# A change to a kernel

A Trainium2 kernel in raw Bass. Each change is traced through the code before it is run; then its result is given, and at the end why.

## The inputs

From the reference program:

~~~python
D_MODEL = 2048
BATCH = 1
SEQ = 256
DEPTH = 1
CHUNK = 64
N_META = 16
LEFT_PAD = CHUNK - N_META
Q_BLOCK = 128
MLA_HEADS = 16
Q_LORA = 512
KV_LORA = 512
QK_NOPE = 128
QK_ROPE = 64
V_HEAD = 128
MLA_WIDTH = MLA_HEADS * V_HEAD
MLA_SCALE = (QK_NOPE + QK_ROPE) ** -0.5
RET_HEADS = 8
RET_DK = 256
RET_DV = 256
RET_WIDTH = RET_HEADS * RET_DV
ROPE_BASE = 10000.0
IN_SIZES = (Q_LORA, KV_LORA, QK_ROPE, RET_HEADS * RET_DK, RET_HEADS * RET_DK, RET_WIDTH, RET_WIDTH, D_MODEL, D_MODEL)
IN_WIDTH = sum(IN_SIZES)
N_GROUPS = 4
EXPERTS_PER_GROUP = 8
N_EXPERTS = N_GROUPS * EXPERTS_PER_GROUP
TOP_K = 2
D_FF_EXPERT = 512
MOE_BLOCK = 128
ALPHA = (2.0 * DEPTH) ** 0.25
BETA = (8.0 * DEPTH) ** -0.25
LN_EPS = 1e-5
kernel_name = 'hybrid_mla_retention_hmoe_deepnorm'
_drawn_inputs = setup_inputs
def setup_inputs(seed: int = 0) -> dict:
    key = jax.random.key(seed)
    ks = jax.random.split(key, 24)
    f32 = jnp.float32
    def nrm(k, shape, scale):
        return jax.random.normal(k, shape, f32) * scale
    return {
        'x': nrm(ks[0], (BATCH, SEQ, D_MODEL), 1.0),
        'meta': nrm(ks[1], (N_META, D_MODEL), 1.0),
        'ln_in_g': 1.0 + nrm(ks[2], (D_MODEL,), 0.02),
        'ln_in_b': nrm(ks[3], (D_MODEL,), 0.02),
        'w_in': nrm(ks[4], (DEPTH, D_MODEL, IN_WIDTH), D_MODEL ** -0.5),
        'w_uq': nrm(ks[5], (DEPTH, Q_LORA, MLA_HEADS * (QK_NOPE + QK_ROPE)), Q_LORA ** -0.5),
        'w_ukv': nrm(ks[6], (DEPTH, KV_LORA, MLA_HEADS * (QK_NOPE + V_HEAD)), KV_LORA ** -0.5),
        'cq_g': 1.0 + nrm(ks[7], (DEPTH, Q_LORA), 0.02),
        'ckv_g': 1.0 + nrm(ks[8], (DEPTH, KV_LORA), 0.02),
        'ret_gn_g': 1.0 + nrm(ks[9], (DEPTH, RET_WIDTH), 0.02),
        'w_pa': nrm(ks[10], (DEPTH, MLA_WIDTH, D_MODEL), BETA * MLA_WIDTH ** -0.5),
        'w_pb': nrm(ks[11], (DEPTH, RET_WIDTH, D_MODEL), BETA * RET_WIDTH ** -0.5),
        'w_out': nrm(ks[12], (DEPTH, D_MODEL, D_MODEL), BETA * D_MODEL ** -0.5),
        'ln1_g': 1.0 + nrm(ks[13], (DEPTH, D_MODEL), 0.02),
        'ln1_b': nrm(ks[14], (DEPTH, D_MODEL), 0.02),
        'w_group': nrm(ks[15], (DEPTH, D_MODEL, N_GROUPS), D_MODEL ** -0.5),
        'b_group': nrm(ks[16], (DEPTH, N_GROUPS), 0.01),
        'w_expert': nrm(ks[17], (DEPTH, D_MODEL, N_EXPERTS), D_MODEL ** -0.5),
        'b_expert': nrm(ks[18], (DEPTH, N_EXPERTS), 0.01),
        'w1': nrm(ks[19], (DEPTH, N_EXPERTS, D_MODEL, D_FF_EXPERT), D_MODEL ** -0.5),
        'w3': nrm(ks[20], (DEPTH, N_EXPERTS, D_MODEL, D_FF_EXPERT), D_MODEL ** -0.5),
        'w2': nrm(ks[21], (DEPTH, N_EXPERTS, D_FF_EXPERT, D_MODEL), BETA * D_FF_EXPERT ** -0.5),
        'ln2_g': 1.0 + nrm(ks[22], (DEPTH, D_MODEL), 0.02),
        'ln2_b': nrm(ks[23], (DEPTH, D_MODEL), 0.02),
    }
def setup_inputs(seed=0):
    import zlib
    import numpy as np
    out = dict(_drawn_inputs(seed))
    spreads = {}
    factors = {'w_uq': 2.671,
     'cq_g': 8.0,
     'ckv_g': 8.0,
     'ret_gn_g': 32.166,
     'b_expert': 16.603,
     'ln2_g': 22.495,
     'ln2_b': 22.981,
     'b_group': 40.806}
    for name, (base, spread) in spreads.items():
        noise = np.random.default_rng([zlib.crc32(name.encode()), seed]).standard_normal(out[name].shape)
        drawn = base * np.exp(spread * noise) if base else spread * noise
        out[name] = __import__('jax').numpy.asarray(drawn.astype(out[name].dtype))
    for name, factor in factors.items():
        out[name] = (out[name] * factor).astype(out[name].dtype)
    return out
~~~

## The kernel

This version passes the check below. Parts that the changes do not touch are left out, as marked.

~~~python
from contextlib import ExitStack
import concourse.bass as bass
from concourse import mybir
F32 = mybir.dt.float32
F32R = mybir.dt.float32r
I32 = mybir.dt.int32
U32 = mybir.dt.uint32
ALU = mybir.AluOpType
ACT = mybir.ActivationFunctionType
AXX = mybir.AxisListType.X
P = 128
D_MODEL = 2048
KD = D_MODEL // P
N_META = 16
SEQ = 256
TT = SEQ // P
LT = N_META + SEQ
# ... lines 18 to 20 left out
H_MLA, NOPE, ROPE, VH = 16, 128, 64, 128
RANK = 512
KR = RANK // P
MLA_SCALE = (NOPE + ROPE) ** -0.5
MLA_PAIRS = H_MLA // 2
H_RET, DK = 8, 256
RET_PAIRS = H_RET // 2
C_CQ, C_CKV, C_KR = 0, 512, 1024
# ... lines 29 to 38 left out
U = 2048
# ... lines 40 to 42 left out
N_CKV = 0
N_CQ = N_CKV + 4
N_KR = N_CQ + 4
N_KV = N_KR + 1
N_Q = N_KV + MLA_PAIRS
# ... lines 48 to 53 left out
def need(eng, sem, value):
    if not isinstance(value, int) or value > 0:
        eng.wait_ge(sem, value)
class Chain:
    def __init__(self, eng, sem):
        self.eng, self.sem, self.count, self.shift = eng, sem, 0, 0
    def after(self, ins):
        ins.then_inc(self.sem, 1)
# ... lines 62 to 68 left out
def moe_trunk(nc, ins, out):
# ... lines 70 to 78 left out
    def sem(name):
        return ctx.enter_context(nc.semaphore(name))
    with ctx:
        raw1 = place("raw1", [P, RING1, U], 0)
        wl = place("wl", [P, RING1, U], 0, F32R)
        wh = place("wh", [P, RING1, U], 65536, F32R)
# ... lines 85 to 107 left out
        SEEN = [(t, slice(64 * c, 64 * (c + 1)), KT0 * t, KT0 * t + (KT0, KT1)[t] - 64 * (1 - c))
# ... lines 109 to 115 left out
        cos_a = place("cos_a", [P, LT], 201728)
        sin_a = place("sin_a", [P, LT], 202816)
# ... lines 118 to 134 left out
        ident = place("ident", [P, P], K0)
        rot = place("rot", [P, P], K0 + 512)
        ones = place("ones", [P, P], K0 + 1024)
        cos_b = place("cos_b", [P, LT], K0 + 1536)
        sin_b = place("sin_b", [P, LT], K0 + 2624)
        kr = place("kr", [P, 2, LT], K0 + 3712)
        lngb = place("lngb", [P, 2, KD], K0 + 6336)
        lng, lnb = lngb[:, 0, :], lngb[:, 1, :]
        cg = place("cg", [P, 2, KR], K0 + 6464)
        gng = place("gng", [P, KD], K0 + 6496)
# ... lines 145 to 152 left out
        gap = place("gap", [P, 1], K0 + 7072 + 512)
        grow = place("grow", [2 * KD, P], K0 + 7072)
        nmu0 = place("nmu0", [P, TT], K0 + 7776)
        negm = place("negm", [P, TT + 1], K0 + 7872)
        nmr = place("nmr", [P, TT + 1], K0 + 7904)
        rs0 = place("rs0", [P, TT], K0 + 7840)
# ... lines 159 to 165 stand in the diff
        s_wh = sem("s_wh")
        s_wl = sem("s_wl")
        s_wused = sem("s_wused")
        s_half = sem("s_half")
        s_var = sem("s_var")
# ... lines 171 to 190 left out
        s_gc0 = sem("s_gc0")
# ... lines 192 to 222 left out
        s_mth = sem("s_mth")
        s_mtl = sem("s_mtl")
        w_in, w_uq, w_ukv = ins["w_in"][0], ins["w_uq"][0], ins["w_ukv"][0]
        w_pa, w_pb, w_out = ins["w_pa"][0], ins["w_pb"][0], ins["w_out"][0]
        def rows(w, u, c0, width=512):
# ... lines 228 to 240 stand in the diff
        SCRATCH_ROWS = 2 * SEQ
        OUTSIDE = 4 * SCRATCH_ROWS
        raw2 = place("raw2", [P, RING2, U], 0)
        wl2 = place("wl2", [P, RING2, U], 0, F32R)
        wh2 = place("wh2", [P, HELD, U], 65536, F32R)
# ... lines 246 to 287 left out
        before = place("before", [P, P], K0 + 3072)
# ... lines 289 to 366 left out
        def sync_experts(sp):
            def load(turn, x, src):
                n = 24 * turn + x if isinstance(turn, int) else None
                if n is not None and n < RING2:
                    if n < 4:
                        sp.wait_ge(s_ob, 2 * RET_PAIRS + 1)
                    else:
                        sp.wait_ge(s_wused, N_UNITS)
                else:
                    if n == RING2:
                        sp.wait_ge(s_h1, TT)
                        sp.wait_ge(s_lg, 1)
                        sp.dma_start(ln2g[:, :], ins["ln2_g"].broadcast_to([P, D_MODEL])).then_inc(s_ln2, 16)
                    done(sp, turn, x - RING2)
                sp.dma_start(unit_view(raw2, slot2(x)) if len(src.shape) == 3 else raw2[:, slot2(x), :],
                             src).then_inc(s_raw2[slot2(x)], 16)
# ... lines 383 to 412 left out
            sp.dma_start(ln2b[:, :], ins["ln2_b"].broadcast_to([P, D_MODEL])).then_inc(s_ln2b, 16)
# ... lines 414 to 419 left out
        def stage_constants(pool):
            pool.wait_ge(s_m, 9)
            for dst, src in ((ln1g[:, :], ins["ln1_g"].broadcast_to([P, D_MODEL])),
# ... lines 423 to 429 left out
                pool.dma_start(dst, src).then_inc(s_c2, 16)
# ... lines 431 to 454 left out
        def scalar_experts(act):
            def hi(turn, x):
                if x % 24 in XR:
                    return
                act.wait_ge(s_raw2[slot2(x)], landed2(turn, x))
                if isinstance(turn, int) and 24 * turn + x < HELD:
                    act.wait_ge(s_wused, N_UNITS)
                else:
                    done(act, turn, x - HELD)
                nc.scalar.activation(wh2[:, x % HELD, :], raw2[:, slot2(x), :], ACT.Copy).then_inc(s_wh2, 1)
            def gathered(g, par, q, bank=None):
                act.wait_ge(s_gt, 8 * g + q + 1)
                nc.scalar.activation(xg[:, par, 2 * q:2 * q + 2, :, :],
                                     ps[:, bank or 7 - q % 2, :].rearrange("p (k a c) -> p k a c", k=2, a=2),
                                     ACT.Copy).then_inc(s_xg, 1)
            def copy_up(turn, x, j, v):
                done(act, turn, x)
                need(act, s_hm, j)
                nc.scalar.activation(ab[:, v, :], ps[:, v, :], ACT.Copy).then_inc((s_ac, s_bc)[v], 1)
# ... lines 474 to 476 left out
            def outputs(turn, x, j, par, before_):
                done(act, turn, x)
                need(act, s_scat[par], 16 * before_)
                nc.scalar.activation(yall[0:SLOTS, par, :].rearrange("p (b c) -> p b c", b=4), ps[0:SLOTS, 2:6, :],
                                     ACT.Copy, scale=wsc[0:SLOTS, par:par + 1]).then_inc(s_yc, 1)
# ... lines 482 to 518 left out
            def weights_exp():
                for n in range(2):
                    act.wait_ge(s_r1, n + 1)
                    dst = eg if n == 0 else ex
                    nc.scalar.activation(dst[:, :, :], dst[:, :, :], ACT.Exp).then_inc(s_r2, 1)
            hi(0, 0)
            hi(0, 1)
            for t in range(TT):
                act.wait_ge(s_h1, t + 1)
                nc.scalar.activation(xh1[:, t, :, :], mrg[:, t, :].rearrange("q (p k) -> q k p", k=KD),
                                     ACT.Copy).then_inc(s_xh1, 1)
# ... lines 530 to 544 left out
        def vector_experts(dve, own):
# ... lines 546 to 560 left out
            def stream_rest(t):
                dve.wait_ge(s_xh1, t + 1)
                nc.vector.tensor_tensor(xl1[:, t, :, :], mrg[:, t, :].rearrange("q (p k) -> q k p", k=KD),
                                        xh1[:, t, :, :].bitcast(F32), ALU.subtract).then_inc(s_xl1, 1)
            def lo(turn, x):
                if x % 24 in XR:
                    return
                dve.wait_ge(s_wh2, split_units(turn, x) + 1)
                nc.vector.tensor_tensor(wl2[:, slot2(x), :], raw2[:, slot2(x), :], wh2[:, x % HELD, :].bitcast(F32),
                                        ALU.subtract).then_inc(s_wl2, 1)
# ... lines 571 to 621 left out
            def combine_weights():
                own.after(nc.vector.tensor_reduce(rs[:, 2:4], gl, AXX, ALU.max))
                nc.vector.tensor_tensor(eg[:, :, :], gl, b3(rs[:, 2:4], G), ALU.subtract).then_inc(s_r1, 1)
# ... lines 625 to 630 left out
                nc.vector.tensor_tensor(ex[:, :, 1], rs[:, 12:14], rs[:, 14:16], ALU.subtract).then_inc(s_r1, 1)
# ... lines 632 to 661 left out
            def hidden(j, par, before_):
# ... lines 663 to 675 left out
                nc.vector.tensor_tensor(hx[:, :, SLOTS:2 * SLOTS], hv[:, :, :], hx[:, :, 0:SLOTS].bitcast(F32),
                                        ALU.subtract).then_inc(s_hxl, 1)
# ... lines 678 to 764 left out
        def tensor_experts(pe, turn_stream, logits):
# ... lines 766 to 799 left out
            def unit(turn, x, pairs_, start, stop):
# ... lines 801 to 806 left out
                for i, (o, s, c) in enumerate(pairs_):
                    st, sp_ = (start and (i == 0 or not one)), (stop and (i == 3 or not one))
                    if raw:
                        m = nc.tensor.matmul(o, s.bitcast(F32), raw2[:, slot2(x), c:c + 512], start=st, stop=sp_,
                                             skip_group_check=True)
                    else:
                        nc.tensor.matmul(o, s, wh2[:, x % HELD, c:c + 512], start=st, stop=False, skip_group_check=True)
                        m = nc.tensor.matmul(o, s, wl2[:, slot2(x), c:c + 512], start=False, stop=sp_,
                                             skip_group_check=True)
# ... lines 816 to 821 left out
            def mix(turn, j, a, *waits):
# ... lines 823 to 832 left out
                for t in range(TT):
                    m = nc.tensor.matmul(ps[:, 7, 0:2], pd[:, t, a, :], wdc[:, t, a, :], start=t == 0, stop=t == 1,
                                         skip_group_check=True)
                m.then_inc(s_hm, 1)
            def pair(turn, par, first=False, early=False):
                for x in body(first):
# ... lines 839 to 854 left out
                    if early and k == 8:
                        pe.wait_ge(s_mxr, 1)
                        nc.tensor.transpose(ps[0:1, 5, 0:P], rs[:, 18:19], ident[:, :]).then_inc(s_mxt, 1)
# ... lines 858 to 862 left out
                    if k == 8:
                        need(pe, s_bc, j)
                    if k == 12:
                        pe.wait_ge(s_ac, j + 1)
                    if k == 16:
                        pe.wait_ge(s_hxl, j + 1)
                        need(pe, s_ye[1], turn)
# ... lines 870 to 913 left out
            more = pe.value_load(nxi[0:1, 0:1], min_val=0, max_val=ROUNDS - 1)
            with pe.If(more > 0):
                with pe.Fori(0, more) as r:
                    one_round(PAIRS * (r + 1))
        block = ctx.enter_context(nc.Block())
# ... lines 919 to 925 stand in the diff
            def load(n, turn, dst, src):
                need(sp, s_wused, n - RING1 + 1 + 4 * turn if n >= RING1 or not isinstance(turn, int) or turn else 0)
                sp.dma_start(dst, src).then_inc(s_raw[n % RING1], 16)
            def job(n, turn, w, c0):
                for u in range(4):
                    load(n + u, turn, unit_view(raw1, (n + u) % RING1), rows(w, u, c0))
# ... lines 932 to 938 stand in the diff
            need(sp, s_wused, N_KR - RING1 + 1)
            kr_dst = raw1[:, N_KR % RING1, :].rearrange("p (k n) -> p k n", k=KD)
            kr_src = w_in[:, C_KR:C_KR + ROPE].rearrange("(k p) n -> p k n", p=P)
            sp.dma_start(kr_dst[:, :, 0:ROPE], kr_src).then_inc(s_raw[N_KR % RING1], 16)
            sp.dma_start(kr_dst[:, :, ROPE:2 * ROPE], kr_src).then_inc(s_raw[N_KR % RING1], 16)
            for g in range(MLA_PAIRS):
                load(N_KV + g, 0, unit_view(raw1, (N_KV + g) % RING1), rows(w_ukv, 0, 512 * g))
            for g in range(MLA_PAIRS):
                n = N_Q + g
                sp.wait_ge(s_wused, n - RING1 + 1)
                dst = unit_view(raw1, n % RING1, 384)
                src = rows(w_uq, 0, 384 * g, 384)
                head = NOPE + ROPE
                for to, at, width in ((0, 0, head), (head + ROPE, head, NOPE), (head, head + NOPE, ROPE)):
                    sp.dma_start(dst[:, :, to:to + width], src[:, :, at:at + width]).then_inc(s_raw[n % RING1], 16)
            with sp.Fori(1, 4 + 1) as i:
                job(N_GA, i - 1, w_in, C_GA + 512 * i - 512)
            with sp.Fori(1, 4 + 1) as i:
                job(N_PA, i - 1, w_pa, 512 * i - 512)
            sp.wait_ge(s_oa, H_MLA + 1)
            sp.dma_start(decay[:, :, :], ins["decay"]).then_inc(s_dec, 16)
            sp.dma_start(decay_m[:, :, :], ins["decay_m"]).then_inc(s_dec, 16)
            with sp.Fori(1, RET_PAIRS + 1) as i:
                for j, c in enumerate((C_RK, C_RQ, C_RV, C_RG)):
                    job(N_RET + 4 * j, 4 * (i - 1), w_in, c + 512 * i - 512)
            with sp.Fori(1, 4 + 1) as i:
                job(N_GB, 2 * (i - 1), w_in, C_GB + 512 * i - 512)
                job(N_GB + 4, 2 * (i - 1), w_pb, 512 * i - 512)
            sp.wait_ge(s_wused, N_GB + 28)
            sp.wait_ge(s_gst, 16)
            for j in range(4):
                c = slice(512 * j, 512 * (j + 1))
                sp.dma_start(xr[:, :, c], ins["x"][0, :, c].rearrange("(t p) n -> p t n", p=P)).then_inc(s_rx[j], 16)
                for v in range(2):
                    sp.dma_start(gr[:, v, c], gscr[v:v + 1, c].broadcast_to([P, 512])).then_inc(s_rx[j], 16)
                job(N_OUT, j, w_out, 512 * j)
            sync_experts(sp)
        @block.scalar
        def _(act):
            def hi(n, turn=0):
                landed = 16 * (n // RING1 + 1 + turn + more_loads(n))
                act.wait_ge(s_raw[n % RING1], landed)
                need(act, s_wused, n - RING1 + 1 + 4 * turn if n >= RING1 else 0)
                c = 4 * unit_width(n)
                nc.scalar.activation(wh[:, n % RING1, 0:c], raw1[:, n % RING1, 0:c], ACT.Copy).then_inc(s_wh, 1)
            def affine(b):
                act.wait_ge(s_tr, b + 1)
                need(act, s_hl, b - 3)
                nc.scalar.activation(ht_tmp[:, b % 4, :], ps[:, b % 4, 0:LT], ACT.Identity, bias=lnb[:, b:b + 1],
                                     scale=lng[:, b:b + 1]).then_inc(s_hv, 1)
            def latents(j, last):
                act.wait_ge(s_wused, last + 1)
                b = LAT_BANK[j]
                c = LAT_C0[j]
                nc.scalar.activation(clat[:, j, :, c:LT], ps[:, b:b + 4, c:LT], ACT.Copy)
# ... lines 994 to 998 left out
            def latent_hi(j, count):
                act.wait_ge(s_cn, KR * count)
                c = LAT_C0[j]
                nc.scalar.activation((cqh, ckh)[j][:, :, c:LT], csq[:, j, :, c:LT], ACT.Copy).then_inc(s_ch, 1)
            def key_copy(g):
                act.wait_ge(s_wused, N_KV + g + 1)
                b = 4 * (g % 2)
                nc.scalar.activation(kn[:, 2 * g:2 * g + 2, :], ps[:, b:b + 2, 0:LT], ACT.Copy).then_inc(s_kc, 1)
            def query_copy(g):
                act.wait_ge(s_wused, N_Q + g + 1)
                b = 2 * (g % 4)
                nc.scalar.activation(qro[:, 2 * g + 1, :], ps[:, b + 1, 0:SEQ], ACT.Copy).then_inc(s_qc, 1)
                nc.scalar.activation(qn[:, 2 * g:2 * g + 2, :], ps[:, b, :].rearrange("p (a q) -> p a q", a=2),
                                     ACT.Copy).then_inc(s_qc, 1)
            def softmax(h):
                act.wait_ge(s_mx, h + 1)
                need(act, s_pt, h - 1)
                for t, r, c0, c1 in SEEN:
                    e = nc.scalar.activation(prob[r, h % 2, c0:c1], ps[r, 4 + h % 2, c0:c1], ACT.Exp,
# ... lines 1018 to 1020 left out
            def transposed(h):
                act.wait_ge(s_pt, h + 1)
                need(act, s_pv, h - 1)
                nc.scalar.activation(pt[:, h % 2, :], ps[:, 4 + h % 2, 0:3 * P], ACT.Copy)
                nc.scalar.activation(ptm[0:N_META, h % 2, :], ps[0:N_META, 6 + h % 2, SEQ:2 * SEQ],
                                     ACT.Copy).then_inc(s_ptc, 1)
            def sigmoid_a(c):
                act.wait_ge(s_wused, N_GA + 4 * (c + 1))
                b = 2 * (c % 2)
                nc.scalar.activation(mrg[:, :, 512 * c:512 * (c + 1)], ps[:, b:b + 2, :], ACT.Sigmoid).then_inc(s_g, 1)
            act.wait_ge(s_half, 1)
            nc.scalar.activation(marks[:, 6:7], half[:, 0:1], ACT.Identity).then_inc(s_tab, 1)
# ... lines 1033 to 1046 stand in the diff
                if n == N_CQ + 1:
                    root(1, 1)
                if n == N_KR:
                    latents(0, N_KR - 1)
                if n == N_KV:
                    act.wait_ge(s_wused, N_KR + 1)
                    nc.scalar.activation(krt[:, :], ps[:, 4, 0:LT], ACT.Copy).then_inc(s_krc, 1)
                    root(0, 2)
                if N_KV < n <= N_Q:
# ... lines 1056 to 1062 stand in the diff
                if n == N_CQ + 2:
                    latent_hi(1, 1)
                if n == N_KV + 1:
                    latent_hi(0, 2)
            for i in range(H_MLA + 2):
                if i == 0:
                    query_copy(MLA_PAIRS - 1)
                hi(N_GA + i + 2)
# ... lines 1071 to 1076 left out
            for n in range(N_PA + 2, N_RET):
                hi(n + 2)
            act.wait_ge(s_zero, 1)
            def values(g, x):
                act.wait_ge(s_task, 10 * g + x + 1)
                if x < 2:
                    nc.scalar.activation(vn[:, x, :], ps[:, 6 + x, :], ACT.Copy).then_inc(s_vn, 1)
                else:
                    nc.scalar.activation(vnm[0:N_META, :], ps[0:N_META, 6, :], ACT.Copy).then_inc(s_vn, 1)
            def ret_gate(g):
                act.wait_ge(s_wused, N_RET + 16 * (g + 1))
                nc.scalar.activation(sil[:, :, :], ps[:, 0:2, :], ACT.Sigmoid).then_inc(s_sig, 1)
            def retention(turn, first=False):
                for k in range(16):
                    hi(N_RET + k + 2, 4 * turn)
                    if k == 12:
                        act.wait_ge(s_wused, N_RET + 12 + 16 * turn)
                        act.wait_ge(s_rqr, turn + 1)
                        nc.scalar.activation(vt[:, :, :], ps[:, 2:6, 0:LT], ACT.Copy).then_inc(s_vt, 1)
# ... lines 1096 to 1099 left out
            def gates(turn, first=False):
                for k in range(8):
# ... lines 1102 to 1104 left out
                    hi(N_GB + k + 2, 2 * turn)
                    if k == 4:
                        act.wait_ge(s_wused, N_GB + 4 + 8 * turn)
# ... lines 1108 to 1115 left out
            for b in range(KD):
                act.wait_ge(s_mt, b + 1)
                nc.scalar.activation(oth[:, b, :], ps[:, b % 8, 0:SEQ], ACT.Copy).then_inc(s_mth, 1)
            def turned(j):
                act.wait_ge(s_yt, j + 1)
                act.wait_ge(s_rd, 4)
                nc.scalar.activation(yt[:, 4 * j:4 * j + 4, :],
                                     ps[:, 2 * j:2 * j + 2, :].rearrange("p b (k q) -> p (b k) q", k=2),
                                     ACT.Copy).then_inc(s_ytc, 1)
            for k in range(14):
                hi(N_OUT + k + 2)
            for j in range(4):
                turned(j)
            scalar_experts(act)
        @block.vector
        def _(dve):
            own = Chain(dve, s_dve)
            def lo(n, turn=0):
                dve.wait_ge(s_wh, n + 1 + 4 * turn)
                c = 4 * unit_width(n)
                nc.vector.tensor_tensor(wl[:, n % RING1, 0:c], raw1[:, n % RING1, 0:c],
                                        wh[:, n % RING1, 0:c].bitcast(F32), ALU.subtract).then_inc(s_wl, 1)
# ... lines 1138 to 1149 left out
                nc.vector.tensor_scalar_mul(negm[0:r, t:t + 1], mv[0:r, t, 0:1], -1.0)
                nc.vector.tensor_scalar_add(var[0:r, t:t + 1], mv[0:r, t, 1:2], EPS).then_inc(s_var, 1)
            for tile in tiles:
                moments(*tile)
            dve.wait_ge(s_rstd, 3)
            for c in range(2):
# ... lines 1156 to 1171 stand in the diff
                c = LAT_C0[j]
                nc.vector.tensor_scalar(crs[:, j, c:LT], ps[:, SS_BANK[j], c:LT], 1.0 / RANK, EPS, ALU.mult,
                                        ALU.add).then_inc(s_sv, 1)
            def scale_latents(j, count):
                dve.wait_ge(s_sq, count)
                c = LAT_C0[j]
                own.after(nc.vector.reciprocal(crs[:, j, c:LT], crs[:, j, c:LT]))
                for b in range(KR):
                    nc.vector.scalar_tensor_tensor(csq[:, j, b, c:LT], clat[:, j, b, c:LT], cg[:, j, b:b + 1],
                                                   crs[:, j, c:LT], ALU.mult, ALU.mult).then_inc(s_cn, 1)
            def latent_lo(j, count):
# ... lines 1183 to 1185 left out
                nc.vector.tensor_tensor(l[:, :, c:LT], csq[:, j, :, c:LT], h[:, :, c:LT].bitcast(F32),
                                        ALU.subtract).then_inc(s_cl, 1)
            def rotary_key():
                dve.wait_ge(s_krot, 1)
                own.after(nc.vector.tensor_tensor(krt2[:, :], ps[:, 7, 0:LT], sin_a[:, :], ALU.mult))
                own.after(nc.vector.tensor_tensor(krt[:, :], krt[:, :], cos_a[:, :], ALU.mult))
                for a in range(2):
                    r = slice(ROPE * a, ROPE * (a + 1))
                    k = nc.vector.tensor_tensor(kr[r, a, :], krt[r, :], krt2[r, :], ALU.add)
                k.then_inc(s_kr, 1)
            def value_copy(g):
                dve.wait_ge(s_wused, N_KV + g + 1)
# ... lines 1198 to 1200 left out
            def rotary_queries(g):
                dve.wait_ge(s_rotd, g + 1)
                b = 2 * (g % 4) + 1
                raw, dst = qro[:, 2 * g + 1, :], qro[:, 2 * g, :]
                nc.vector.tensor_tensor(dst, ps[:, b, SEQ:2 * SEQ], sin_a[:, X0:LT], ALU.mult)
                own.after(nc.vector.tensor_tensor(raw, raw, cos_a[:, X0:LT], ALU.mult))
                nc.vector.tensor_tensor(dst, dst, raw, ALU.add).then_inc(s_qr, 1)
            def maxima(h):
                dve.wait_ge(s_sc, h + 1)
                need(dve, s_ex, h - 1)
                for t, r, c0, c1 in SEEN:
                    m = nc.vector.tensor_reduce(amax[r, h % 2, t:t + 1], ps[r, 4 + h % 2, c0:c1], AXX, ALU.max)
                own.after(m)
                nc.vector.tensor_scalar_mul(amax[:, h % 2, :], amax[:, h % 2, :], -MLA_SCALE).then_inc(s_mx, 1)
            def probabilities(h):
                dve.wait_ge(s_ex, h + 1)
                own.after(nc.vector.reciprocal(asum[:, h % 2, :], asum[:, h % 2, :]))
                for t, (c0, c1) in enumerate(((0, KT0), (KT0, KT0 + KT1))):
                    s = nc.vector.tensor_scalar_mul(prob[:, h % 2, c0:c1], prob[:, h % 2, c0:c1],
                                                    asum[:, h % 2, t:t + 1])
                s.then_inc(s_pn, 1)
            def store_head(h):
                dve.wait_ge(s_pv, h + 1)
                src = ps[:, 6 + h % 2, 0:SEQ]
                own.after(nc.vector.tensor_scalar_mul(oth[:, h, :], src, 1.0))
                nc.vector.tensor_tensor(otl[:, h, :], src, oth[:, h, :].bitcast(F32), ALU.subtract).then_inc(s_oa, 1)
            def merge_a(c):
                dve.wait_ge(s_wused, N_PA + 4 * (c + 1))
                dve.wait_ge(s_g, c + 2)
                b, dst = 2 * (c % 2), mrg[:, :, 512 * c:512 * (c + 1)]
                nc.vector.tensor_tensor(dst, ps[:, b:b + 2, :], dst, ALU.mult).then_inc(s_m, 1)
            for n in range(N_GA):
                if n == N_CQ + 1:
# ... lines 1234 to 1237 left out
                if N_KV < n <= N_Q:
                    value_copy(n - N_KV - 1)
                if n >= N_Q + 2:
                    rotary_queries(n - N_Q - 2)
                lo(n + 2)
                if n < 2:
                    for b in range(4 * n + 8, 4 * n + 12):
                        split_input(b)
                if n == 2:
                    nc.vector.tensor_copy(rs0[:, :], rstd[:, 0:TT])
                    nc.vector.tensor_scalar_mul(nmu0[:, :], mv[:, 0:TT, 0], -1.0)
                    nc.vector.memset(kr[:, :, :], 0.0)
                if n == 3:
# ... lines 1251 to 1256 stand in the diff
                    latent_lo(1, 1)
                if n == N_KV:
                    scale_latents(0, 2)
                if n == N_KV + 1:
                    latent_lo(0, 2)
            for i in range(H_MLA + 3):
                if i < 2:
                    rotary_queries(MLA_PAIRS - 2 + i)
                if i >= 3:
                    store_head(i - 3)
                if i < H_MLA + 2:
                    lo(N_GA + i + 2)
# ... lines 1269 to 1273 left out
            for n in range(N_PA + 2, N_RET):
                lo(n + 2)
# ... lines 1276 to 1278 left out
            def merge_b(turn):
                dve.wait_ge(s_wused, N_GB + 8 * (turn + 1))
                dst = mrg[:, :, bass.ds(512 * turn, 512)]
                own.after(nc.vector.tensor_tensor(gtmp[:, :, :], ps[:, 2:4, :], gate[:, :, :], ALU.mult))
                nc.vector.tensor_tensor(dst, dst, gtmp[:, :, :], ALU.add).then_inc(s_m, 1)
            def gates(turn, first=False):
                for k in range(8):
                    lo(N_GB + k + 2, 2 * turn)
# ... lines 1287 to 1291 left out
            def rope(dst, banks, width, c0, done):
                x1, x2 = banks
                cb = cos_b[:, c0:LT].unsqueeze(1).broadcast_to([P, 2, width])
                sb_ = sin_b[:, c0:LT].unsqueeze(1).broadcast_to([P, 2, width])
                ta, tb = rope_t[:, 0, :, 0:width], rope_t[:, 1, :, 0:width]
                nc.vector.tensor_tensor(ta, x2, sb_, ALU.mult)
                own.after(nc.vector.tensor_tensor(dst[:, :, 0, :], x1, cb, ALU.mult))
                nc.vector.tensor_tensor(dst[:, :, 0, :], dst[:, :, 0, :], ta, ALU.subtract)
                nc.vector.tensor_tensor(tb, x1, sb_, ALU.mult)
                own.after(nc.vector.tensor_tensor(dst[:, :, 1, :], x2, cb, ALU.mult))
                nc.vector.tensor_tensor(dst[:, :, 1, :], dst[:, :, 1, :], tb, ALU.add).then_inc(done, 1)
# ... lines 1303 to 1334 left out
            def store_retained(g, a):
# ... lines 1336 to 1343 left out
                nc.vector.tensor_tensor(otl[:, blk, :], obt[:, :, :], oth[:, blk, :].bitcast(F32),
                                        ALU.subtract).then_inc(s_ob, 1)
# ... lines 1346 to 1360 left out
            def retention(turn, first=False):
                for k in range(16):
# ... lines 1363 to 1365 left out
                    if k == 4:
                        dve.wait_ge(s_wused, N_RET + 4 + 16 * turn)
# ... lines 1368 to 1372 left out
                    if k == 8:
                        dve.wait_ge(s_wused, N_RET + 8 + 16 * turn)
# ... lines 1375 to 1387 left out
            for b in range(KD):
                dve.wait_ge(s_mth, b + 1)
                nc.vector.tensor_tensor(otl[:, b, :], ps[:, b % 8, 0:SEQ], oth[:, b, :].bitcast(F32),
                                        ALU.subtract).then_inc(s_mtl, 1)
            def residual(j):
                dve.wait_ge(s_rx[j], 48)
                c = slice(512 * j, 512 * (j + 1))
# ... lines 1395 to 1403 left out
            def copy_out(j):
                dve.wait_ge(s_wused, N_OUT + 4 * (j + 1))
                c = slice(512 * j, 512 * (j + 1))
# ... lines 1407 to 1423 left out
            for k in range(14):
                lo(N_OUT + k + 2)
# ... lines 1426 to 1431 left out
                if k == 6:
                    dve.wait_ge(s_wsp, 1)
                    nc.vector.tensor_copy(wsumb[:, :, :], ps[:, 7, 0:2 * (N_GROUPS + N_EXP)].rearrange(
                        "p (a n) -> p a n", a=2)).then_inc(s_wsc, 1)
            copy_out(3)
# ... lines 1437 to 1452 stand in the diff
                inverse_roots(2 * i + 5, 2, 4)
            stage_constants(pool)
            inverse_roots(2 * RET_PAIRS + 4, 0, 4)
            pool_experts(pool)
# ... lines 1457 to 1465 stand in the diff
                        c = 512 * k + P * b
                        for j, (w, s) in enumerate(((wh, hth), (wh, htl), (wl, hth))):
                            m = nc.tensor.matmul(ps[:, bank, col:col + width], w[:, n % RING1, c:c + P],
# ... lines 1469 to 1475 stand in the diff
                for k in range(4):
                    if k and between:
                        between(4 * u + k - 1)
                    for t in range(TT):
                        c = c0 + P * t
                        for j, (s, w) in enumerate(((sh, wh), (sh, wl), (sl, wh))):
                            m = nc.tensor.matmul(ps[:, bank + t, :], s[:, 4 * u + k, c:c + P],
                                                 w[:, n % RING1, 512 * k:512 * (k + 1)],
                                                 start=u == 0 and k == 0 and j == 0,
                                                 stop=u == 3 and k == 3 and j == 2, skip_group_check=True)
                m.then_inc(s_wused, 1)
            def turn_input(b):
                turn_first(b)
                turn_second(b)
            def turn_first(b):
                need(pe, s_hv, b - 3)
                nc.tensor.transpose(ps[:, b % 4, 0:X0], xme[:, P * b:P * (b + 1)], ident[0:N_META, 0:N_META])
                nc.tensor.transpose(ps[:, b % 4, X0:X1], xin[:, 0, P * b:P * (b + 1)], ident[:, :])
            def turn_second(b):
                pe.wait_ge(s_xn, 1 if b < KD // 2 else 2)
                nc.tensor.transpose(ps[:, b % 4, X1:LT], xin[:, 1, P * b:P * (b + 1)], ident[:, :]).then_inc(s_tr, 1)
            def square_sums(j, count):
                pe.wait_ge(s_lat, count)
                for b in range(KR):
# ... lines 1500 to 1505 stand in the diff
            pe.wait_ge(s_xa, 2)
            for b in range(4):
# ... lines 1508 to 1527 stand in the diff
                                         start=k == 0 and j == 0, stop=k == KD - 1 and j == 2)
            m.then_inc(s_wused, 1)
            square_sums(0, 2)
            pe.wait_ge(s_krc, 1)
            nc.tensor.matmul(ps[:, 7, 0:LT], rot[:, :], krt[:, :], start=True, stop=True).then_inc(s_krot, 1)
            def keys(g):
                n = N_KV + g
                pe.wait_ge(s_wl, n + 1)
                need(pe, s_kc, g - 1)
                if g == 1:
                    pe.wait_ge(s_sv, 2)
                for a in range(2):
                    for k in range(4):
                        c = 512 * k + 256 * a
                        for j, (w, s) in enumerate(((wh, ckh), (wh, ckl), (wl, ckh))):
                            nc.tensor.matmul(ps[:, 4 * (g % 2) + a, 0:LT], w[:, n % RING1, c:c + NOPE], s[:, k, :],
                                             start=k == 0 and j == 0, stop=k == 3 and j == 2)
            def values(g):
                n, bank = N_KV + g, 4 * (g % 2) + 2
                need(pe, s_vc, g - 1)
                if g == 1:
                    pe.wait_ge(s_kr, 1)
                w4 = [w[:, n % RING1, :].rearrange("p (k a c) -> p k a c", k=4, a=2) for w in (wh, wl)]
                for r, b, col, c, opens in ((P, 0, 0, X0, True), (P, 0, 2 * VH, X1, False), (N_META, 1, 0, 0, True)):
                    for k in range(4):
                        for j, (s, w) in enumerate(((ckh, w4[0]), (ckh, w4[1]), (ckl, w4[0]))):
                            m = nc.tensor.matmul(ps[0:r, bank + b, col:col + 2 * VH], s[:, k, c:c + r],
                                                 w[:, k, :, NOPE:NOPE + VH],
                                                 start=opens and k == 0 and j == 0, stop=k == 3 and j == 2,
                                                 skip_group_check=True)
                m.then_inc(s_wused, 1)
            def queries(g):
                n, bank = N_Q + g, 2 * (g % 4)
                pe.wait_ge(s_wl, n + 1)
                if g < 4:
                    pe.wait_ge(s_kc, MLA_PAIRS - 1 + g // 2)
                    pe.wait_ge(s_vc, MLA_PAIRS - 1 + g // 2)
# ... lines 1565 to 1567 left out
                for b, col, opens, part in ((0, 0, True, 0), (0, SEQ, False, 2), (1, 0, True, 1)):
                    for k in range(4):
                        c = 384 * k + P * part
                        for j, (w, s) in enumerate(((wh, cqh), (wh, cql), (wl, cqh))):
                            m = nc.tensor.matmul(ps[:, bank + b, col:col + SEQ], w[:, n % RING1, c:c + P], s[:, k, X0:LT],
                                                 start=opens and k == 0 and j == 0, stop=k == 3 and j == 2,
                                                 skip_group_check=True)
                m.then_inc(s_wused, 1)
            def rotate(g):
                pe.wait_ge(s_qc, 2 * g + 1)
                nc.tensor.matmul(ps[:, 2 * (g % 4) + 1, SEQ:2 * SEQ], rot[:, :], qro[:, 2 * g + 1, :], start=True,
                                 stop=True, skip_group_check=True).then_inc(s_rotd, 1)
            def attend(h):
                g, a = divmod(h, 2)
                pe.wait_ge(s_qc, 2 * g + 2)
                pe.wait_ge(s_qr, g + 1 if h > 1 else MLA_PAIRS - 1)
                need(pe, s_ptc, h - 1)
                for t, (c0, kt) in enumerate(((0, KT0), (KT0, KT1))):
# ... lines 1586 to 1590 left out
            def turn_probs(h):
                pe.wait_ge(s_pn, h + 1)
                if h < 2:
                    pe.wait_ge(s_qr, MLA_PAIRS)
# ... lines 1595 to 1602 left out
            def weigh(h):
# ... lines 1604 to 1609 left out
                nc.tensor.matmul(o[:, P:SEQ], vx[:, 1, v], pt[:, h % 2, SEQ:3 * P], start=False, stop=True,
                                 skip_group_check=True).then_inc(s_pv, 1)
# ... lines 1612 to 1668 left out
            def ret_values(g, x):
                r, c0, bank = ((P, X0, 6), (P, X1, 7), (N_META, 0, 6))[x]
# ... lines 1671 to 1697 left out
            def retain(g, a):
                pe.wait_ge(s_std, 3 * g + 3)
                v = slice(DK * a, DK * (a + 1))
                for t in range(TT):
                    o = ps[:, 6 + a, DK * t:DK * (t + 1)]
                    nc.tensor.matmul(o, stm[:, a, P * t:P * (t + 1)], vnm[:, v], start=True, stop=False,
                                     skip_group_check=True)
                    m = nc.tensor.matmul(o, st[:, a, P * t:P * (t + 1)], vn[:, 0, v], start=False, stop=t == 0,
                                         skip_group_check=True)
                m = nc.tensor.matmul(o, st[:, a, 2 * P:3 * P], vn[:, 1, v], start=False, stop=True,
                                     skip_group_check=True)
# ... lines 1709 to 1727 left out
            def retention(turn, first=False):
                for k in range(16):
# ... lines 1730 to 1740 left out
                    elif k < 8:
                        t_unit(n, 4 * turn, u, [(0, 0, True), (0, SEQ, False), (1, 0, True), (1, SEQ, False)],
                               c0=X0, width=SEQ)
# ... lines 1744 to 1776 left out
            for j in range(4):
# ... lines 1778 to 1780 left out
                for u in range(4):
                    n = N_OUT + 4 * j + u
                    pe.wait_ge(s_wl, n + 1)
# ... lines 1784 to 1790 left out
                    m.then_inc(s_wused, 1)
# ... lines 1792 to 1799 left out
def tables(np):
# ... lines 1801 to 1808 left out
    out["cos_a"], out["sin_a"] = np.tile(c, (4, 1)), np.tile(s, (4, 1))
    out["cos_b"], out["sin_b"] = angles(DK)
    rot = np.zeros((P, P), f)
# ... lines 1812 to 1857 left out
~~~

## The check

Each version is built for the chip and then run in the instruction-level simulator with its race detector on. The run must end, and the outputs must be finite and agree with the reference within bounds. A version can fail by a data race, a semaphore race, a deadlock, NaN or inf, wrong values, a read of memory that it has not written, or a refusal by the build. The simulator fills memory that was never written with NaN and refuses most reads of bytes that still belong to an earlier tile.

## Change 1, to the kernel above

~~~diff
--- before.py
+++ after.py
@@ -159,7 +159,11 @@
         xr = place("xr", [P, TT, D_MODEL], 98304)
         gr = place("gr", [P, 2, D_MODEL], 114688)
         ps = ctx.enter_context(nc.psum_tensor("ps", [P, 8, 512], F32))
+        s_ident = sem("s_ident")
         s_const = sem("s_const")
+        s_late = sem("s_late")
+        s_wh0 = sem("s_wh0")
+        s_wl0 = sem("s_wl0")
         s_x = [sem(f"s_x{t}") for t in range(TT + 1)]
         s_zero = sem("s_zero")
         s_raw = [sem(f"s_raw{i}") for i in range(RING1)]
@@ -228,13 +232,11 @@
             return w[512 * u:512 * (u + 1), bass.ds(c0, width)].rearrange("(k p) n -> p k n", p=P)
         def unit_view(t, slot, width=512):
             return t[:, slot, 0:4 * width].rearrange("p (k n) -> p k n", k=4)
-        CONSTS = [(ident[:, :], ins["ident"]), (lng[:, :], ins["ln_in_g"]),
-                  (lnb[:, :], ins["ln_in_b"]), (ones[:, :], ins["ones"]),
-                  (cg[:, 0, :], ins["cq_g"]), (cg[:, 1, :], ins["ckv_g"]),
-                  (rot[:, :], ins["rot"]), (cos_a[:, :], ins["cos_a"]), (sin_a[:, :], ins["sin_a"]),
-                  (cos_b[:, :], ins["cos_b"]), (sin_b[:, :], ins["sin_b"]),
-                  (gng[:, :], ins["ret_gn_g"])]
-        N_CONST = len(CONSTS)
+        CONSTS = [(lng[:, :], ins["ln_in_g"]), (lnb[:, :], ins["ln_in_b"]), (ones[:, :], ins["ones"])]
+        LATE = [(cg[:, 0, :], ins["cq_g"]), (cg[:, 1, :], ins["ckv_g"]), (rot[:, :], ins["rot"]),
+                (cos_a[:, :], ins["cos_a"]), (sin_a[:, :], ins["sin_a"]), (cos_b[:, :], ins["cos_b"]),
+                (sin_b[:, :], ins["sin_b"]), (gng[:, :], ins["ret_gn_g"])]
+        N_CONST, N_LATE = len(CONSTS), len(LATE)
         XR = (10, 22)
         X_SPLIT = [sum(y not in XR for y in range(x)) for x in range(25)]
         PAIRS = N_EXP // 2
@@ -919,7 +921,7 @@
         def unit_width(n):
             return 384 if N_Q <= n < N_GA else 512
         def more_loads(n):
-            split = {N_KR: 1, **{N_Q + g: 2 for g in range(MLA_PAIRS)}}
+            split = {N_CKV: 1, N_KR: 1, **{N_Q + g: 2 for g in range(MLA_PAIRS)}}
             return sum(m for x, m in split.items() if x <= n and x % RING1 == n % RING1)
         @block.sync
         def _(sp):
@@ -932,7 +934,11 @@
             sp.dma_start(xme[:, :], ins["meta"]).then_inc(s_x[TT], 16)
             for t in range(TT):
                 sp.dma_start(xin[:, t, :], ins["x"][0, P * t:P * (t + 1), :]).then_inc(s_x[t], 16)
-            job(N_CKV, 0, w_in, C_CKV)
+            for c in range(2):
+                sp.dma_start(unit_view(raw1, 0)[:, 2 * c:2 * c + 2, :],
+                             rows(w_in, 0, C_CKV)[:, 2 * c:2 * c + 2, :]).then_inc(s_raw[0], 16)
+            for u in range(1, 4):
+                load(N_CKV + u, 0, unit_view(raw1, u), rows(w_in, u, C_CKV))
             sp.wait_ge(s_gc0, 1)
             sp.dma_start(gscr.rearrange("a (k p) -> (a k) p", p=P), grow[:, :]).then_inc(s_gst, 16)
             job(N_CQ, 0, w_in, C_CQ)
@@ -1033,14 +1039,22 @@
             for i, (c, r, x) in enumerate(((TT, N_META, xme[:, :]), (0, P, xin[:, 0, :]))):
                 act.wait_ge(s_nmr, i + 1)
                 nc.scalar.activation(x, x, ACT.Identity, bias=nmr[0:r, c:c + 1], scale=rstd[0:r, c:c + 1]).then_inc(s_xa, 1)
-            hi(0)
             act.wait_ge(s_const, 16 * N_CONST)
             act.wait_ge(s_gt0, 1)
             nc.scalar.activation(grow[:, :], ps[0:2 * KD, 7, 0:P], ACT.Copy).then_inc(s_gc0, 1)
-            for b in range(8):
-                affine(b)
-                if b == 7:
-                    hi(1)
+            for c in range(2):
+                affine(c)
+                act.wait_ge(s_raw[0], 16 * (c + 1))
+                nc.scalar.activation(wh[:, 0, U // 2 * c:U // 2 * (c + 1)], raw1[:, 0, U // 2 * c:U // 2 * (c + 1)],
+                                     ACT.Copy).then_inc((s_wh0, s_wh)[c], 1)
+            affine(2)
+            affine(3)
+            hi(1)
+            affine(4)
+            affine(5)
+            hi(2)
+            affine(6)
+            affine(7)
             for n in range(N_GA):
                 if n == N_CQ:
                     latents(1, N_CQ - 1)
@@ -1056,7 +1070,8 @@
                     key_copy(n - N_KV - 1)
                 if n > N_Q:
                     query_copy(n - N_Q - 1)
-                hi(n + 2)
+                if n:
+                    hi(n + 2)
                 if n < 2:
                     for b in range(4 * n + 8, 4 * n + 12):
                         affine(b)
@@ -1156,16 +1171,21 @@
                 h = slice(D_MODEL // 2 * c, D_MODEL // 2 * (c + 1))
                 nc.vector.tensor_scalar(xin[:, 1, h], xin[:, 1, h], mv[:, 1, 0:1], rstd[:, 1:2], ALU.subtract,
                                         ALU.mult).then_inc(s_xn, 1)
-            lo(0)
             def split_input(b):
                 dve.wait_ge(s_hv, b + 1)
                 nc.vector.tensor_scalar_mul(hth[:, b, :], ht_tmp[:, b % 4, :], 1.0).then_inc(s_hh, 1)
                 dve.wait_ge(s_hh, b + 1)
                 nc.vector.tensor_tensor(htl[:, b, :], ht_tmp[:, b % 4, :], hth[:, b, :].bitcast(F32),
                                         ALU.subtract).then_inc(s_hl, 1)
-            for b in range(8):
+            for c in range(2):
+                split_input(c)
+                h = slice(U // 2 * c, U // 2 * (c + 1))
+                dve.wait_ge((s_wh0, s_wh)[c], 1)
+                nc.vector.tensor_tensor(wl[:, 0, h], raw1[:, 0, h], wh[:, 0, h].bitcast(F32),
+                                        ALU.subtract).then_inc((s_wl0, s_wl)[c], 1)
+            for b in range(2, 8):
                 split_input(b)
-                if b == 7:
+                if b == 4:
                     lo(1)
             def mean_square(j, count):
                 dve.wait_ge(s_ss, count)
@@ -1251,6 +1271,8 @@
                     nc.vector.memset(ptm[:, :, :], 0.0)
                     nc.vector.memset(prob[:, :, :], 0.0)
                     own.after(nc.vector.memset(vm[:, :], 0.0))
+                if n == N_CQ:
+                    dve.wait_ge(s_late, 16 * N_LATE)
                 if n == N_CQ + 1:
                     scale_latents(1, 1)
                 if n == N_CQ + 2:
@@ -1437,16 +1459,22 @@
             vector_experts(dve, own)
         @block.gpsimd
         def _(pool):
+            pool.dma_start(ident[:, :], ins["ident"]).then_inc(s_ident, 16)
             for dst, src in CONSTS:
                 pool.dma_start(dst, src).then_inc(s_const, 16)
             pool.wait_ge(s_half, 1)
             def inverse_roots(count, c0, c1):
                 pool.wait_ge(s_var, count)
                 nc.gpsimd.tensor_tensor(rstd[:, c0:c1], var[:, c0:c1], half[:, c0:c1], ALU.pow).then_inc(s_rstd, 1)
+            def late(c0, c1):
+                for dst, src in LATE[c0:c1]:
+                    pool.dma_start(dst, src).then_inc(s_late, 16)
+            late(0, 2)
             for i, c in enumerate((TT, 0)):
                 inverse_roots(i + 1, c, c + 1)
                 pool.wait_ge(s_rstd, i + 1)
                 nc.gpsimd.tensor_tensor(nmr[:, c:c + 1], negm[:, c:c + 1], rstd[:, c:c + 1], ALU.mult).then_inc(s_nmr, 1)
+                late(3 * i + 2, 3 * i + 5)
             inverse_roots(3, 1, 2)
             with pool.Fori(0, RET_PAIRS) as i:
                 inverse_roots(2 * i + 4, 0, 2)
@@ -1457,9 +1485,14 @@
             inverse_roots(2 * RET_PAIRS + 5, 0, 2)
         @block.tensor
         def _(pe):
-            def t_unit(n, turn, u, banks, c0=0, width=LT, ready=None):
-                need(pe, s_wl, n + 1 + 4 * turn)
+            def t_unit(n, turn, u, banks, c0=0, width=LT, ready=None, turned=None):
+                if ready == 0:
+                    pe.wait_ge(s_wl0, 1)
+                else:
+                    need(pe, s_wl, n + 1 + 4 * turn)
                 for k in range(4):
+                    if ready == 0 and k == 2:
+                        pe.wait_ge(s_wl, 1)
                     if ready is not None:
                         pe.wait_ge(s_hl, ready + k + 1)
                     for b, (bank, col, opens) in enumerate(banks):
@@ -1469,7 +1502,10 @@
                                                  s[:, 4 * u + k, c0:c0 + width],
                                                  start=opens and u == 0 and k == 0 and j == 0,
                                                  stop=u == 3 and k == 3 and j == 2, skip_group_check=True)
-                m.then_inc(s_wused, 1)
+                    if k == 3:
+                        m.then_inc(s_wused, 1)
+                    if turned is not None:
+                        turn_input(turned + k)
             def n_unit(n, turn, u, bank, srcs, c0, between=None):
                 sh, sl = srcs
                 need(pe, s_wl, n + 1 + 4 * turn)
@@ -1500,6 +1536,9 @@
                     m = nc.tensor.matmul(ps[:, SS_BANK[j], LAT_C0[j]:LT], ones[:, :], csq[:, j, b, LAT_C0[j]:LT],
                                          start=b == 0, stop=b == KR - 1)
                 m.then_inc(s_ss, 1)
+            pe.wait_ge(s_ident, 16)
+            for _ in range(40):
+                nc.tensor.matmul(ps[:, 6, 0:P], ident[:, :], ident[:, :], start=True, stop=True, skip_group_check=True)
             pe.wait_ge(s_const, 16 * N_CONST)
             nc.tensor.transpose(ps[0:2 * KD, 7, 0:P], lngb[:, :, :].rearrange("p a k -> p (a k)"),
                                 ident[:, :]).then_inc(s_gt0, 1)
@@ -1508,20 +1547,16 @@
                 turn_first(b)
             for b in range(4):
                 turn_second(b)
-            for b in range(4, 8):
-                turn_input(b)
+            pe.wait_ge(s_gc0, 1)
             for u in range(4):
-                if u == 0:
-                    pe.wait_ge(s_gc0, 1)
-                t_unit(N_CKV + u, 0, u, [(4 + b, 0, True) for b in range(4)], ready=4 * u)
-                if u < 2:
-                    for b in range(4 * u + 8, 4 * u + 12):
-                        turn_input(b)
+                t_unit(N_CKV + u, 0, u, [(4 + b, 0, True) for b in range(4)], ready=4 * u,
+                       turned=4 * u + 4 if u < 3 else None)
             for u in range(4):
                 t_unit(N_CQ + u, 0, u, [(b, X0, True) for b in range(4)], c0=X0, width=SEQ)
                 if u == 0:
                     square_sums(1, 1)
             pe.wait_ge(s_wl, N_KR + 1)
+            pe.wait_ge(s_late, 16 * N_LATE)
             for k in range(KD):
                 for j, (w, s) in enumerate(((wh, hth), (wh, htl), (wl, hth))):
                     m = nc.tensor.matmul(ps[:, 4, 0:LT], w[:, N_KR % RING1, P * k:P * (k + 1)], s[:, k, :],
~~~

### Trace

1. Hunks in order.
 - New semaphores `s_ident`, `s_late`, `s_wh0`, `s_wl0`.
 - `CONSTS` shrinks to lng, lnb and ones. Eight tables move to `LATE`, and ident stands alone.
 - `more_loads` gains `N_CKV: 1`.
 - SP: unit 0 arrives as two DMAs on `s_raw[0]`; units 1 to 3 arrive through `load`.
 - Scalar: unit 0's high part is done in two halves, and `hi(1)`, `hi(2)` move between affines.
 - Vector: unit 0's low part is done in halves, `lo(1)` moves to b == 4, and there is a new wait on `s_late`.
 - Pool: the ident DMA comes first, and `late` DMAs are spread among the roots.
 - Tensor: `t_unit` gains `turned` and a split wait; 40 warm-up matmuls go to bank 6; the turns are interleaved; there is a wait on `s_late` before the key unit.

2. Ring size. The retention job passes `4 * (i - 1)` as turn for 16 units per trip, and `landed` adds `turn` per slot, so each slot is loaded 4 times in 16 units. RING1 is therefore 4. Units 0, 4, 8 and 12 share slot 0. Names: N_CKV=0, N_CQ=4, N_KR=8, N_KV=9.

3. Does `more_loads` still count the landings? For n=4: 16*(1+1+0+1)=48, and the DMAs on `s_raw[0]` are two for unit 0 and one for unit 4, so 48. For n=8 the extra is 2: 16*(2+1+2)=80, and the DMAs are 2+1+2=5, so 80. The entry adds 1 to every later unit of slot 0 only. The totals agree.

4. The split load. SP issues, with no wait between them:
 `sp.dma_start(unit_view(raw1, 0)[:, 2 * c:2 * c + 2, :], ...).then_inc(s_raw[0], 16)` for c=0 and c=1.
 The scalar engine then does `act.wait_ge(s_raw[0], 16 * (c + 1))`. At c=0 this asks for 16 and is followed by a read of `raw1[:, 0, 0:1024]`. Question: does a count of 16 mean that the first DMA has landed?
 The Trainium skill's DMA page says that each participating SDMA engine adds its own +1 when its share lands, and that completion is not FIFO per issuing engine. It also warns that two DMAs in flight on one semaphore can fill the count before the earlier one has landed. For a 128-partition tile k is 16, so the sixteen increments can be ten from DMA 0 and six from DMA 1.
 Does anything hold back the second DMA? It follows at once on SP, with no wait on `s_raw[0]` or on the scalar engine. Does anything else guard the first half? `affine(0)` waits for `s_tr`, which depends on meta and x loads under their own semaphores. No other line orders the read after DMA 0.
 So the wait for 16 can be met by different increments, and the ACTIVATE may read bytes that have not landed. The wait for 32 at c=1 is sound. The visible multi-DMA waits elsewhere ask for totals: `s_rx[j]` at 48, `s_const` at 16*N_CONST, the key unit at its full count. The x tiles have a semaphore each.

5. Could the vector engine's write add a second fault? `wl` and `raw1` share address 0, so the low part overwrites `raw1[:, 0, h]` in place. Half 0 is columns 0:1024 and half 1 is 1024:2048, and `unit_view` puts k=0,1 in the first half. The in-place write of half 0 does not touch DMA 1's bytes. However, it is ordered behind DMA 0 only by the same count of 16, so it inherits step 4's weakness.

6. Semaphore counts for unit 0. `s_wh0` and `s_wl0` get one increment each; `s_wh` gets 1 from half 1, then `hi(1)` gives 2, `hi(2)` gives 3, and `hi(3)` at n=1 gives 4. The skipped `hi(n + 2)` at n=0 is the moved `hi(2)`. `s_wl` gets 1 from half 1, `lo(1)` gives 2, `lo(2)` at n=0 gives 3. `lo(1)` waits for `s_wh` at 2, as required. Consistent.

7. Do the interleaved turns deadlock? PE at u=0, k=0 needs `s_wl0` 1 and `s_hl` 1, then turns block 4, which needs `s_hv` 1. Scalar has done affine 0 to 3 and `hi(1)` with no dependence on those turns; affine 3 needs `s_tr` 4, which comes from the first four turns. Affine 4 waits for `s_tr` 5, from k=0, and affine 5 for 6, from k=1. `hi(2)` needs only its load. Affine 6 comes after k=2, which needs `s_wl` 1 and `s_hl` 3.
 Vector splits blocks 2 to 4, runs `lo(1)` (ready after `hi(1)`), then splits 5 to 7. At u=1, k=0, PE needs `s_wl` 2 and `s_hl` 5, both available, and turns block 8 for affine 8. At u=2, k=0, PE needs `s_wl` 3 and `s_hl` 9, given by `lo(2)` and the split of block 8; it turns block 12, which affine 12 reads after `hi(3)`. At u=3 `turned` is None, blocks 0 to 15 being done. No cycle.

8. PSUM in the turns. Block b goes to bank b%4, and `need(pe, s_hv, b - 3)` orders it behind affine b-4. The latents are in banks 4 to 7, so no bank is shared. Bank 7's gain transpose is read by the scalar copy that raises `s_gc0`, and PE waits on that before u=0.

9. Warm-up. It reads ident after `s_ident` 16, is legal as fp32 128 by 128, and writes bank 6 columns 0:128. Bank 6's first real matmul is on the same engine with `start` set. PE's later transposes of lngb, xme and xin sit behind the same ident wait.

10. Late tables. `late(0,2)`, `late(2,5)` and `late(5,8)` issue all 8, and both printed waits ask for 128, the full total. cg, cos_a and sin_a on vector are first read after n=4; rot on PE is first read after its own wait. `ones` remains in `CONSTS`. Readers in left-out lines are not visible.

11. `s_wused` is raised only at k == 3, from the last matmul of that k and before the following turn. Slot 0's reload at n=4 therefore still waits for unit 0's last reader.

12. Weighing. Counts, banks and order of turns hold. The one unsound place is `act.wait_ge(s_raw[0], 16 * (c + 1))` at c=0: two unordered DMAs feed the semaphore and the wait stops half-way. This is present in every schedule as an ambiguous wait, while the stale read of raw1 is its possible consequence. A race detector that tracks increments is expected to name the semaphore first; the main doubt is whether it treats same-queue DMAs as ordered.

Verdict before the run: it fails with a semaphore race (chance of passing: 13 in 100).

### Result

The version failed with a semaphore race.

~~~text
SemaphoreRace: Activation (I-1153) waits for semaphore $109 s_raw0 >= 16, which can be met by SP (I-181) (incremented it to 16) and also by SP (I-182) (incremented it to 32): on hardware the wait may pass after either.
~~~

## Trying a fix

Step 4 found this fault. I-1153 is the scalar engine's c=0 wait for 16 on `s_raw0`; I-181 and I-182 are SP's two half loads of unit 0. Each half needs its own semaphore, and `more_loads` must then drop its `N_CKV: 1`.

~~~diff
--- before.py
+++ after.py
@@ -165,4 +165,5 @@
         s_wh0 = sem("s_wh0")
         s_wl0 = sem("s_wl0")
+        s_first = sem("s_first")
         s_x = [sem(f"s_x{t}") for t in range(TT + 1)]
         s_zero = sem("s_zero")
@@ -922,5 +923,5 @@
             return 384 if N_Q <= n < N_GA else 512
         def more_loads(n):
-            split = {N_CKV: 1, N_KR: 1, **{N_Q + g: 2 for g in range(MLA_PAIRS)}}
+            split = {N_KR: 1, **{N_Q + g: 2 for g in range(MLA_PAIRS)}}
             return sum(m for x, m in split.items() if x <= n and x % RING1 == n % RING1)
         @block.sync
@@ -937,5 +938,5 @@
             for c in range(2):
                 sp.dma_start(unit_view(raw1, 0)[:, 2 * c:2 * c + 2, :],
-                             rows(w_in, 0, C_CKV)[:, 2 * c:2 * c + 2, :]).then_inc(s_raw[0], 16)
+                             rows(w_in, 0, C_CKV)[:, 2 * c:2 * c + 2, :]).then_inc((s_first, s_raw[0])[c], 16)
             for u in range(1, 4):
                 load(N_CKV + u, 0, unit_view(raw1, u), rows(w_in, u, C_CKV))
@@ -1045,5 +1046,5 @@
             for c in range(2):
                 affine(c)
-                act.wait_ge(s_raw[0], 16 * (c + 1))
+                act.wait_ge((s_first, s_raw[0])[c], 16)
                 nc.scalar.activation(wh[:, 0, U // 2 * c:U // 2 * (c + 1)], raw1[:, 0, U // 2 * c:U // 2 * (c + 1)],
                                      ACT.Copy).then_inc((s_wh0, s_wh)[c], 1)
~~~

Each half's wait now counts sixteen increments of one DMA only. Slot 0's later counts fall by 16: unit 4 waits for 32 and receives 1+1 loads, and unit 8 waits for 64 and receives 1+1+2. Unit 4's load still follows `s_wused`, behind both halves. One more semaphore is taken. The chief doubt is a fault hidden behind this one, such as an early reader of a `LATE` table in a left-out line. Chance of passing: 86 in 100.

The patched version passed the check.

The run confirms the split of the semaphore and the lowered count in `split`; the patched version was not run on a chip. The patch cures the fault, since each wait now asks for the full total of one DMA. It adds no wait and gives up nothing of the change: the halves, the warm-up, the turns and `LATE` all stay. Its cost is one more semaphore. The printed code shows no other place to mend.

## Why change 1 failed

The rule that decides is that an increment which a wait does not mean to count, and which could meet it in place of one that it does count, must be ordered after the wait, or after the increments that the wait does count. DMA 1's increments were ordered after neither. The Trainium skill's DMA page gives the ground: up to 16 SDMA engines each add one as their share lands, so two DMAs in flight on one semaphore can fill a count early. A chip is therefore exposed: the ACTIVATE could read bytes of half 0 not yet landed (not run).

The first kernel loaded unit 0 by `job(N_CKV, 0, w_in, C_CKV)`: one DMA, so 16 was its full count, and the slot's later load waited on `s_wused`.

The trace in hindsight. The verdict was right. Step 4 decided it. Recounted for the failing version: unit 4 needs 48 and unit 8 needs 80 on `s_raw[0]`, as step 3 says; `LATE` totals 128. Step 2's ring of 4 is inferred, since the definition is left out, but the printed turn arithmetic agrees. Step 10 leaves some table readers unseen. The result settles step 12's doubt: the increments of these two DMAs from one queue are not taken as ordered. The patched version keeps the warm-up, the turns, `LATE` and the halves and passes, so the conclusions of steps 6 to 11 hold in the simulator. Step 5's inherited weakness is gone there, because `s_first` orders the first half.

To carry over. When one load is split into several DMAs so that a consumer can start on the first part, and the parts are in flight together, check that no wait stops at a partial count of a semaphore that they share. Give each separately awaited part its own semaphore, or order the later part's issue after the earlier part's landing or after the wait. Any helper that counts landings must match.
